# A change to a kernel

A Trainium2 kernel in raw Bass. Each change is traced through the code before it is run; then its result is given, and at the end why.

## The inputs

From the reference program:

~~~python
D_MODEL = 1024
BATCH = 1
SEQ = 512
DEPTH = 1
HEAD_DIM = 64
DIL_GROUPS = ((128, 1), (512, 4), (2048, 16))
HEADS_PER_GROUP = 4
N_HEADS_A = HEADS_PER_GROUP * len(DIL_GROUPS)
MAX_WINDOW = 2048
N_HEADS_B = 8
QBLOCK = 128
REL_BUCKETS = 32
REL_MAX_DIST = 2048
N_EXPERTS = 64
TOP_K = 8
D_EXPERT = 256
D_SHARED = 256
ROUTE_SCALE = 2.5
TOKEN_BLOCK = 128
EPS = 1e-6
WIDTH_A = 3 * N_HEADS_A * HEAD_DIM
WIDTH_B = 3 * N_HEADS_B * HEAD_DIM
D_IN = WIDTH_A + WIDTH_B + N_HEADS_B
OUT_A = HEADS_PER_GROUP * HEAD_DIM
OUT_B = N_HEADS_B * HEAD_DIM
kernel_name = "hybrid_dilated_fox_moe_block"
_drawn_inputs = setup_inputs
def setup_inputs(seed: int = 0) -> dict:
    key = jax.random.key(seed)
    ks = jax.random.split(key, 24)
    nrm = lambda k, shape, scale: jax.random.normal(k, shape, jnp.float32) * scale
    D = D_MODEL
    return {
        "x": nrm(ks[0], (BATCH, SEQ, D), 1.0),
        "g_mix": 1.0 + nrm(ks[1], (D,), 0.02),
        "w_in": nrm(ks[2], (D, D_IN), D ** -0.5),
        "q_norm_a": 1.0 + nrm(ks[3], (HEAD_DIM,), 0.02),
        "k_norm_a": 1.0 + nrm(ks[4], (HEAD_DIM,), 0.02),
        "q_norm_b": 1.0 + nrm(ks[5], (HEAD_DIM,), 0.02),
        "k_norm_b": 1.0 + nrm(ks[6], (HEAD_DIM,), 0.02),
        "rel_bias": nrm(ks[7], (REL_BUCKETS, N_HEADS_A), 0.5),
        "b_forget": 3.0 + nrm(ks[8], (N_HEADS_B,), 0.5),
        "w_gate": nrm(ks[9], (D, 2 * D), D ** -0.5),
        "b_gate": nrm(ks[10], (2 * D,), 0.02),
        "w_proj_a": nrm(ks[11], (OUT_A, D), OUT_A ** -0.5),
        "w_proj_b": nrm(ks[12], (OUT_B, D), OUT_B ** -0.5),
        "w_out": nrm(ks[13], (D, D), D ** -0.5),
        "g_ffn": 1.0 + nrm(ks[14], (D,), 0.02),
        "w_router": nrm(ks[15], (D, N_EXPERTS), D ** -0.5),
        "router_bias": nrm(ks[16], (N_EXPERTS,), 0.01),
        "w_gate_e": nrm(ks[17], (N_EXPERTS, D, D_EXPERT), D ** -0.5),
        "w_up_e": nrm(ks[18], (N_EXPERTS, D, D_EXPERT), D ** -0.5),
        "w_down_e": nrm(ks[19], (N_EXPERTS, D_EXPERT, D), D_EXPERT ** -0.5),
        "w_gate_s": nrm(ks[20], (D, D_SHARED), D ** -0.5),
        "w_up_s": nrm(ks[21], (D, D_SHARED), D ** -0.5),
        "w_down_s": nrm(ks[22], (D_SHARED, D), D_SHARED ** -0.5),
    }
def setup_inputs(seed=0):
    import zlib
    import numpy as np
    out = dict(_drawn_inputs(seed))
    spreads = {}
    factors = {'q_norm_a': 3.041,
     'k_norm_a': 3.919,
     'b_gate': 5.398,
     'q_norm_b': 2.934,
     'k_norm_b': 2.737}
    for name, (base, spread) in spreads.items():
        noise = np.random.default_rng([zlib.crc32(name.encode()), seed]).standard_normal(out[name].shape)
        drawn = base * np.exp(spread * noise) if base else spread * noise
        out[name] = __import__('jax').numpy.asarray(drawn.astype(out[name].dtype))
    for name, factor in factors.items():
        out[name] = (out[name] * factor).astype(out[name].dtype)
    return out
~~~

## The kernel

This version passes the check below. Parts that the changes do not touch are left out, as marked.

~~~python
import math
from contextlib import ExitStack
import numpy as np
import concourse.bass as bass
from concourse import mybir
P = 128
HEAD_DIM = 64
DIL_GROUPS = ((128, 1), (512, 4), (2048, 16))
HEADS_PER_GROUP = 4
REL_BUCKETS, REL_MAX_DIST = 32, 2048
TOP_K = 8
ROUTE_SCALE = 2.5
EPS = 1e-6
MASKED = -1e30
# ... lines 15 to 18 left out
SEQ = 512
DIST = SEQ + P
def layer(nc, x, g_mix, w_in, q_norm_a, k_norm_a, q_norm_b, k_norm_b, rel_bias, b_forget, w_gate, b_gate,
# ... lines 22 to 24 left out
    ALU, ACT, AX = mybir.AluOpType, mybir.ActivationFunctionType, mybir.AxisListType
    E, D, F = w_gate_e.shape
    N = x.shape[1]
    x_rows, out_rows = x[0], out[0]
    NT, ND, NF = N // P, D // P, F // P
    HG = HEADS_PER_GROUP
    NG = len(DIL_GROUPS)
    HA, HB = HG * NG, b_forget.shape[0]
    WA, WB = HA * HEAD_DIM, HB * HEAD_DIM
    COLS = 512
# ... lines 35 to 38 left out
    ITEMS = SH + E
# ... lines 40 to 45 stand in the diff
    NCHUNK = NIN + 2 * D // COLS
    A_UNITS, B_UNITS, G_UNITS = 5 * NT, NIN * NT, NIN * NT + 2 * D // P
    O_UNITS = G_UNITS + D // COLS * NT
# ... lines 49 to 71 stand in the diff
        uses[bank] += 1
# ... lines 73 to 75 left out
    for n in range(A_UNITS):
        if makes_qk(n - 1):
# ... lines 78 to 88 stand in the diff
                number(("cq",), 1)
# ... lines 90 to 97 stand in the diff
    ctx = ExitStack()
    with ctx:
        def sb(name, shape, dt=f32):
            return ctx.enter_context(nc.sbuf_tensor(name, shape, dt))
        def sem(name):
            return ctx.enter_context(nc.semaphore(name))
# ... lines 104 to 108 left out
        gains = sb("gains", [P, 4])
        bforget = sb("bforget", [HB, 1])
        relb = sb("relb", [REL_BUCKETS + 1, HA])
        frow = sb("frow", [P, NT, HB])
        minus_half = sb("minus_half", [P, HB])
# ... lines 114 to 119 stand in the diff
        gate = sb("gate", [P, 4])
        idxg = [sb(f"idxg{i}", [P, 1], u32) for i in range(4)]
# ... lines 122 to 124 left out
        KB = 256
        arena = sb("arena", [P, 121 * KB])
        w_lo = sb("w_lo", [P, RING, N], mybir.dt.float32r)
        with ExitStack() as split_ctx:
            hT_hi, hT_lo, w_hi = (split_ctx.enter_context(nc.sbuf_tensor(name, [P, blocks, N], mybir.dt.float32r))
                                  for name, blocks in (("hT_hi", ND), ("hT_lo", ND), ("w_hi", RING)))
        arena_x = sb("arena_x", [P, 56 * KB])
        def at(kb, cols):
            a, k = (arena, kb) if kb < 121 else (arena_x, kb - 121)
            return a[:, int(k * KB):int(k * KB) + cols]
# ... lines 135 to 151 stand in the diff
        fx, fa, fe, fl = (arena[0:HB, (88 + 2 * i) * KB:(88 + 2 * i) * KB + N] for i in range(4))
        table_b = arena[0:REL_BUCKETS + 1, 96 * KB:96 * KB + NG * DIST]
        vec = arena[0:HG, 96 * KB + NG * DIST:96 * KB + 2 * NG * DIST]
        sq_x = at(113, D)
# ... lines 156 to 164 stand in the diff
        sq_h = at(88, D)
        hn = at(72, NT * D).rearrange("p (t d) -> p t d", t=NT)
# ... lines 167 to 180 left out
        sel, rep, M, gt, gres = (at(16 + i, NT * E).rearrange("p (t e) -> p t e", t=NT) for i in range(5))
# ... lines 182 to 185 left out
        bank = [ctx.enter_context(nc.psum_tensor(f"bank{i}", [P, 512], f32)) for i in range(8)]
        psD, psS, psT, psV = bank[0:2], bank[2:5], bank[5:7], bank[7]
# ... lines 188 to 192 left out
        chunk_in = [sem(f"chunk_in{i}") for i in range(2)]
# ... lines 194 to 199 stand in the diff
        squared, mean_ready, rnorm_ready = sem("squared"), sem("mean_ready"), sem("rnorm_ready")
# ... lines 201 to 204 left out
        tr_ready = [sem(f"tr_ready{i}") for i in range(2)]
        tr_used = [sem(f"tr_used{i}") for i in range(2)]
        scores_psum, scores_ready, exp_ready = sem("scores_psum"), sem("scores_ready"), sem("exp_ready")
        scores_added = sem("scores_added")
        pv_psum, y_norm = sem("pv_psum"), sem("y_norm")
# ... lines 210 to 239 left out
        def chunk_cols(c):
            return in_chunks[c][2] + (HB if c == VA_LAST else 0) if c < NIN else COLS
        def chunk_landed(c):
            return 16 * (c + 1 + (1 if c >= VA_LAST else 0))
        def raw_of(c, j):
# ... lines 245 to 256 stand in the diff
            for t in range(NT):
# ... lines 258 to 264 left out
            def load_half(c, i):
                cols = in_chunks[c][2] if c < NIN else COLS
                if c < NIN:
                    src = w_in[:, in_chunks[c][1]:in_chunks[c][1] + cols].rearrange("(p j) c -> p j c", p=P)
                elif c < NCHUNK:
                    src = w_gate[:, (c - NIN) * COLS:(c - NIN + 1) * COLS].rearrange("(p j) c -> p j c", p=P)
                else:
                    src = w_out[:, (c - NCHUNK) * COLS:(c - NCHUNK + 1) * COLS].rearrange("(j p) c -> p j c", p=P)
                if c != NCHUNK:
                    after(sp, split_lo, ND * (c - 1) + HALF * (i + 1) if c else 0)
                sp.dma_start(raw[i + (2 if c >= NCHUNK else 0)][:, :, 0:cols], src[:, i * HALF:(i + 1) * HALF, :]).then_inc(chunk_in[i], 16)
                if c == VA_LAST:
                    c0 = 3 * WA + 3 * WB
                    src = w_in[:, c0:c0 + HB].rearrange("(p j) c -> p j c", p=P)
                    sp.dma_start(raw[i][:, :, cols:cols + HB], src[:, i * HALF:(i + 1) * HALF, :]).then_inc(chunk_in[i], 16)
# ... lines 280 to 284 left out
            for c, g in enumerate((q_norm_a, k_norm_a, q_norm_b, k_norm_b)):
                for half in range(2):
                    sp.dma_start(gains[half * HEAD_DIM:(half + 1) * HEAD_DIM, c:c + 1], g.rearrange("(d o) -> d o", o=1)).then_inc(gains_in, 16)
            load_chunk(1)
            sp.dma_start(bgateT[:], b_gate).then_inc(small_in, 16)
            sp.dma_start(gffnT[:], g_ffn.rearrange("(p j) -> p j", p=P)).then_inc(small_in, 16)
            sp.dma_start(rbias[:], router_bias.rearrange("(o e) -> o e", o=1).broadcast_to([P, E])).then_inc(small_in, 16)
            load_chunk(2)
            sp.wait_ge(vec_free, 2 * NG)
            for g in range(NG):
# ... lines 295 to 304 stand in the diff
            sp.dma_start(negc_dram, fe).then_inc(negc_stored, 16)
            for c in range(NIN - 1, NIN + 1):
                load_chunk(c)
            sp.wait_ge(scores_ready, UA)
# ... lines 309 to 317 stand in the diff
            for j in range(4):
                sp.dma_start(wpb[j], w_proj_b[j * P:(j + 1) * P, :]).then_inc(proj_in, 16)
# ... lines 320 to 330 stand in the diff
                t = (w_gate_e, w_up_e, w_down_e)[k]
                src = t[bass.ds(e, 1)].rearrange("o (p j) f -> p (o j) f", p=P)
                dst = (wgu[n][:, 0], wgu[n][:, 1], wd[n])[k]
                sp.dma_start(dst, src).then_inc(w_in_sem[n][k], 16)
# ... lines 335 to 455 left out
        def _(act):
            chain = [0]
            def link(ins):
                chain[0] += 1
                ins.then_inc(act_chain, 1)
                act.wait_ge(act_chain, chain[0])
# ... lines 462 to 469 left out
            def split_block(c, j):
# ... lines 471 to 473 left out
                else:
# ... lines 475 to 484 stand in the diff
                for b in range(2):
                    act.wait_ge(tr_used[b], t + 1)
                cols = slice(t * P, (t + 1) * P)
                nc.scalar.activation(hT_hi[:, :, cols], hT[:, :, cols], ACT.Copy).then_inc(hT_hi_ready, 1)
                for j in range((0, 0, 2, 5)[t], (0, 2, 5, ND)[t]):
                    split_block(0, j)
            def copy_qk(n):
                b, c = order[("qk", n)]
                act.wait_ge(tr_ready[b], c + 1)
                t = n % NT
                kind = unit_kind(n)
# ... lines 496 to 509 stand in the diff
# ... lines 510 to 512 left out
                if makes_qk(n):
                    after(act, summed, sq_count[0])
                    sq_count[0] += 1
                    square(sq[:, 0:COLS], ps[:])
# ... lines 517 to 522 stand in the diff
                    if kind == "vb":
                        act.wait_ge(negc_stored, 16)
                    dst = va[:, t, c0 - 2 * WA:c0 - 2 * WA + cols] if kind == "va" else vb[:, t, :]
                    if n // NT == VA_LAST:
                        nc.scalar.activation(frow[:, t, :], ps[:, cols:cols + HB], ACT.Copy)
                    nc.scalar.activation(dst, ps[:, 0:cols], ACT.Copy).then_inc(dense_used[n % 2], 1)
            def copy_p(key, dst):
                b, c = order[key]
                act.wait_ge(tr_ready[b], c + 1)
                w = dst.shape[1]
# ... lines 533 to 541 stand in the diff
                for s in range(2):
# ... lines 543 to 548 stand in the diff
            for n in range(A_UNITS):
                if n == A_UNITS - 1:
                    exp_a(0)
                dense(n)
# ... lines 553 to 568 stand in the diff
                if u == 2:
                    act.wait_ge(f_abs, 1)
                    nc.scalar.activation(fe, fa, ACT.Exp, scale=-1.0).then_inc(f_exp, 1)
                    act.wait_ge(f_exp, 1)
                    nc.scalar.activation(fl, fe, ACT.Ln, bias=1.0).then_inc(f_ln, 1)
            for v in range(1, UB + 1):
                act.wait_ge(pv_psum, UA + v - 1)
                copy_p(("pb", v - 1, 0), pT_b[:, 0, 0:tile_b(v - 1) + 1, :])
# ... lines 577 to 585 stand in the diff
# ... lines 586 to 669 left out
        def _(dve):
            chain = [0]
            def link(ins):
                chain[0] += 1
                ins.then_inc(dve_chain, 1)
                dve.wait_ge(dve_chain, chain[0])
            means = [0]
            def mean_of(dst, src, count):
# ... lines 678 to 683 stand in the diff
# ... lines 684 to 722 left out
            def forget_logits():
# ... lines 724 to 730 stand in the diff
# ... lines 731 to 739 left out
            def dense(n):
                mean_squares(n)
                over_norm(n)
            def mean_squares(n):
                for c, j in to_split(n):
                    split_block(c, j)
                if makes_qk(n):
                    s = n % 2
                    rows[0] += 1
                    dve.wait_ge(squared, NT + rows[0])
                    nc.vector.tensor_reduce(sumsq[:, s, :], sq[:, 0:COLS].rearrange("p (h d) -> p h d", d=HEAD_DIM), AX.X, ALU.add).then_inc(summed, 1)
                    dve.wait_ge(summed, rows[0])
                    nc.vector.tensor_scalar(mean[:, s, :], sumsq[:, s, :], 1.0 / HEAD_DIM, EPS, ALU.mult, ALU.add).then_inc(mean_ready, 1)
                    means[0] += 1
            def over_norm(n):
                if n is not None and makes_qk(n):
                    s = n % 2
                    dve.wait_ge(rnorm_ready, means[0])
                    if n >= 2 and makes_qk(n - 2):
                        b, c = order[("qk", n - 2)]
                        dve.wait_ge(tr_ready[b], c + 1)
                    nc.vector.tensor_tensor(qkrow[s].rearrange("p (h d) -> p h d", d=HEAD_DIM), psD[s][:].rearrange("p (h d) -> p h d", d=HEAD_DIM),
                                            rnorm[:, s, :].unsqueeze(2).broadcast_to([P, HB, HEAD_DIM]), ALU.mult).then_inc(dense_used[s], 1)
            def copy_p(key, dst):
# ... lines 764 to 793 stand in the diff
                dve.wait_ge(pv_psum, UA + v - 1)
# ... lines 795 to 812 left out
# ... lines 813 to 857 stand in the diff
# ... lines 858 to 1037 left out
        def _(pe):
            def transposes(key, parts):
                b, c = order[key]
                after(pe, tr_used[b], c)
                for n, (src, k) in enumerate(parts):
                    last = nc.tensor.transpose(psT[b][0:src.shape[1], n * P:n * P + k], src, ident[0:k, 0:k])
                last.then_inc(tr_ready[b], 1)
# ... lines 1045 to 1053 left out
            for t in range(NT):
# ... lines 1055 to 1058 left out
                for b in range(2):
# ... lines 1060 to 1068 stand in the diff
                        pe.wait_ge(added, ND - 1 + n % 2)
# ... lines 1070 to 1074 left out
                    pe.wait_ge(split_lo, ND * c + j + 1)
# ... lines 1076 to 1125 stand in the diff
                after(pe, scores_ready, UA + v)
                for c0 in range(0, w, 2 * P):
                    c1 = min(c0 + 2 * P, w)
                    for s, h in enumerate(heads_b(v)):
                        rows = slice(s * HEAD_DIM, (s + 1) * HEAD_DIM)
# ... lines 1131 to 1156 left out
            for u in range(1, UA + 1):
                if u < UA:
                    scores_a(u)
                else:
                    for b in range(2):
# ... lines 1162 to 1172 stand in the diff
# ... lines 1173 to 1179 left out
            for v in range(1, UB + 1):
# ... lines 1181 to 1183 left out
                for s in range(2):
# ... lines 1185 to 1196 stand in the diff
            for m in range(ND):
# ... lines 1198 to 1205 stand in the diff
                    last = nc.tensor.matmul(psS[m % 2][:], wpb[j][:, m * P:(m + 1) * P], yTb[:, j, :], start=(j == 0), stop=(j == 3))
# ... lines 1207 to 1343 left out
    tiles = SEQ // P
# ... lines 1345 to 1359 left out
    for g, (window, step) in enumerate(DIL_GROUPS):
# ... lines 1361 to 1379 left out
~~~

## The check

Each version is built for the chip and then run in the instruction-level simulator with its race detector on. The run must end, and the outputs must be finite and agree with the reference within bounds. A version can fail by a data race, a semaphore race, a deadlock, NaN or inf, wrong values, a read of memory that it has not written, or a refusal by the build. The simulator fills memory that was never written with NaN and refuses most reads of bytes that still belong to an earlier tile.

## Change 1, to the kernel above

~~~diff
--- before.py
+++ after.py
@@ -40,6 +40,7 @@
     hn_dram = nc.dram_tensor("hn_dram", [N, D], f32, kind="Internal").ap()
     vec_dram = nc.dram_tensor("vec_dram", [HA, DIST], f32, kind="Internal")
     negc_dram = nc.dram_tensor("negc_dram", [HB, N], f32, kind="Internal").ap()
+    share_dram = nc.dram_tensor("share_dram", [HG, NG, N], f32, kind="Internal")
     in_chunks = [("qk", 0, COLS), ("qk", COLS, COLS), ("qk", 2 * COLS, COLS), ("va", 3 * COLS, COLS),
                  ("va", 4 * COLS, 3 * WA - 4 * COLS), ("qb", 3 * WA, WB), ("kb", 3 * WA + WB, WB), ("vb", 3 * WA + 2 * WB, WB)]
     NIN = len(in_chunks)
@@ -49,23 +50,23 @@
     unit_kind = lambda n: in_chunks[n // NT][0] if n < B_UNITS else "gate"
     makes_qk = lambda n: 0 <= n < B_UNITS and unit_kind(n) in ("qk", "qb", "kb")
     VA_LAST = 4
-    UA, UB = HG * NT, HB * 2
-    def key_blocks_a(u):
-        i = u % NT
-        return [(0 if g else max(0, i - 1), i + 1) for g in range(NG)]
+    UA, UB = HG // 2 * NT, HB // 2 * NT
+    def tile_a(u):
+        return u % NT
     def blocks_a(u):
-        return [(g, b) for g, (b0, b1) in enumerate(key_blocks_a(u)) for b in range(b0, b1)]
+        return [(0, tile_a(u) - 1)][:tile_a(u)] + [(g, tile_a(u)) for g in range(NG)]
+    def first_col_a(u):
+        return P * (NG + 1 - len(blocks_a(u)))
     def tile_b(v):
         return (0, NT - 1, 1, NT - 2)[v % NT]
     def heads_b(v):
         return (2 * (v // NT), 2 * (v // NT) + 1)
     def width_b(v):
         return P * (tile_b(v) + 1)
-    SPREAD = (B_UNITS - A_UNITS) * ND // UA
-    def spread(u):
-        return [divmod(A_UNITS * ND + k, ND) for k in range(SPREAD * (u - 1), SPREAD * u)]
-    def finishes(u):
-        return ([n for n, j in spread(u) if j == ND - 1] + [None])[0] if u else None
+    def dense_beside(u):
+        k = B_UNITS - A_UNITS
+        return range(A_UNITS + k * (u - 1) // UA, A_UNITS + k * u // UA)
+    stats_turned, STAT_BANK = {1: (0, 1), 2: (2,), 4: (3, 4), 5: (5,)}, (0, 1, 0, 0, 1, 0)
     uses, order = [0, 0], {}
     def number(key, bank):
         order[key] = (bank, uses[bank])
@@ -78,11 +79,11 @@
             number(("qk", n - 1), n % 2)
     for u in range(UA + 1):
         if u >= 1:
-            for r in range(-(-len(blocks_a(u - 1)) // 4)):
-                number(("pa", u - 1, r), r % 2)
-            n = finishes(u)
-            if n is not None and makes_qk(n - 1):
-                number(("qk", n - 1), 1)
+            for s in range(2):
+                number(("pa", u - 1, s), s)
+            for n in dense_beside(u):
+                if makes_qk(n - 1):
+                    number(("qk", n - 1), 1)
             if u == 1:
                 number(("f",), 0)
             if u == 5:
@@ -90,8 +91,8 @@
     for v in range(1, UB + 1):
         for r in range(2):
             number(("pb", v - 1, r), r)
-    for r in range(2):
-        number(("y", r), r)
+        for k in stats_turned.get(v, ()):
+            number(("st", k), STAT_BANK[k])
     for t in range(NT):
         for b in range(2):
             number(("h", t, b), b)
@@ -114,6 +115,8 @@
         sumsq = sb("sumsq", [P, 2, HB]); mean = sb("mean", [P, 2, HB]); rnorm = sb("rnorm", [P, 2, HB])
         rowmax = sb("rowmax", [P, 2, 2]); negmax = sb("negmax", [P, 2, 2]); rowsum = sb("rowsum", [P, 2, 2]); rowinv = sb("rowinv", [P, 2, 2])
         cq = sb("cq", [P, NT, HB])
+        rowmax_a = sb("rowmax_a", [P, 2, 2, NG + 1])
+        negmax_a, rowsum_a = sb("negmax_a", [P, NG, NT, HG]), sb("rowsum_a", [P, NG, NT, HG])
         turn = sb("turn", [16, 1])
         cmax = sb("cmax", [P, 1]); over = sb("over", [P, ROUNDS]); oround = sb("oround", [P, 1]); rounds_i = sb("rounds_i", [P, 1], i32)
         gsum = sb("gsum", [P, NT]); ginv = sb("ginv", [P, NT]); m8 = sb("m8", [P, NT, 8])
@@ -135,17 +138,16 @@
         raw = [at(8 * i, ND // 2 * COLS).rearrange("p (j c) -> p j c", j=ND // 2) for i in range(4)]
         qTa, kTa = (at(k, HA // 2 * N).rearrange("p (h t) -> p h t", h=HA // 2) for k in (16, 28))
         va = at(40, NT * WA).rearrange("p (t c) -> p t c", t=NT)
-        bias_near = at(52, HG * 2 * P).rearrange("p (h u) -> p h u", h=HG)
-        bias_far = at(56, (HA - HG) * N).rearrange("p (h u) -> p h u", h=HA - HG)
+        bias_a = at(52, HG * (NG + 1) * P).rearrange("p (h u) -> p h u", h=HG)
+        yT_a = at(60, 2 * NG * N).rearrange("p (w g t) -> p w g t", w=2, g=NG)
         qTb, kTb = (at(k, HB // 2 * N).rearrange("p (h t) -> p h t", h=HB // 2) for k in (72, 80))
         vb = at(88, NT * WB).rearrange("p (t c) -> p t c", t=NT)
-        sc_a = [at(96 + 5 * i, 10 * P) for i in range(2)]
-        pT_a = at(106, 10 * P).rearrange("p (b q) -> p b q", q=P)
+        sc_a = [at(96 + 4 * i, 2 * (NG + 1) * P).rearrange("p (s c) -> p s c", s=2) for i in range(2)]
+        pT_a = at(104, 2 * (NG + 1) * P).rearrange("p (s b q) -> p s b q", s=2, q=P)
         sc_b = [at(96 + 4 * i, 2 * N) for i in range(2)]
         pT_b = at(104, 2 * N).rearrange("p (s b q) -> p s b q", s=2, q=P)
         sq = at(111, COLS)
         qkrow = [at(113 + 2 * i, COLS) for i in range(2)]
-        yrow_a = at(117, NT * HG * HEAD_DIM).rearrange("p (t c) -> p t c", t=NT)
         xin = [at(16 + 4 * i, D) for i in range(NT)]
         xn = [at(32 + 4 * i, D) for i in range(2)]
         hT = at(72, ND * N).rearrange("p (j t) -> p j t", j=ND)
@@ -156,9 +158,12 @@
         negc = at(16, HB * N).rearrange("p (h t) -> p h t", h=HB)
         yTb = at(32, 4 * N).rearrange("p (j t) -> p j t", j=4)
         gates = at(40, 2 * D // P * N).rearrange("p (m t) -> p m t", m=2 * D // P)
-        wpa = [at(k, D) for k in (108, 112)]
+        share = arena[0:HG, 108 * KB:108 * KB + NG * N].rearrange("h (g t) -> h g t", g=NG)
+        total, part, least = (arena[0:HG, (114 + 2 * i) * KB:(114 + 2 * i) * KB + N] for i in range(3))
+        share_b = at(108, 2 * NG * N).rearrange("p (w g t) -> p w g t", w=2, g=NG)
+        wpa = [at(k, D) for k in (110, 116)]
         wpb = [at(4 * i, D) for i in range(4)]
-        yTa = at(72, 2 * N).rearrange("p (j t) -> p j t", j=2)
+        yTa = [at(k, N) for k in (108, 114)]
         merged = [at(84 + 2 * i, N) for i in range(2)]
         gated = [at(88 + 2 * i, N) for i in range(2)]
         x1 = [at(k, D) for k in (32, 36, 92, 117)]
@@ -194,6 +199,9 @@
         split_hi, split_lo, half_used = sem("split_hi"), sem("split_lo"), sem("half_used")
         hT_hi_ready, hT_lo_ready = sem("hT_hi_ready"), sem("hT_lo_ready")
         merged_hi = sem("merged_hi")
+        bias_masked, share_ready, share_stored, combined = sem("bias_masked"), sem("share_ready"), sem("share_stored"), sem("combined")
+        share_in = [sem(f"share_in{w}") for w in range(2)]
+        apart_ready, apart_exp = sem("apart_ready"), sem("apart_exp")
         vec_free, vec_stored, bias_in = sem("vec_free"), sem("vec_stored"), sem("bias_in")
         vec_psum, negc_ready, negc_stored = sem("vec_psum"), sem("negc_ready"), sem("negc_stored")
         negc_in = [sem(f"negc_in{i}") for i in range(4)]
@@ -245,12 +253,16 @@
             return raw[j // HALF + (2 if c >= NCHUNK else 0)][:, j % HALF, 0:chunk_cols(c)]
         def split_of(t, c, j):
             return t[:, (ND * c + j) % RING, 0:chunk_cols(c)]
+        def in_token_order(g, by_token, by_tile):
+            r, tiles = ((1, NT), (4, 4), (16, 16))[g]
+            by_tile = by_tile.rearrange("p (r m) -> p r m", r=tiles)[:, :, ::-1]
+            by_token = by_token.rearrange("p (m r) -> p r m", r=r) if g else by_token.rearrange("p (r m) -> p r m", r=tiles)
+            return by_token, by_tile
         def to_split(n):
             c, t = n // NT + 1, n % NT
             if c == NCHUNK or c >= NCHUNK + D // COLS:
                 return []
             return [(c, j) for j in ({0: (0, 1), 1: (2, 3), NT - 1: range(HALF, ND)}.get(t, ()))]
-        yTa_turned = (tr_ready[order[("y", 1)][0]], order[("y", 1)][1] + 1)
         block = ctx.enter_context(nc.Block())
         @block.sync
         def _(sp):
@@ -295,10 +307,12 @@
                 sp.dma_start(vec_dram.ap()[g * HG:(g + 1) * HG], vec[:, g * DIST:(g + 1) * DIST]).then_inc(vec_stored, 16)
             load_chunk(3)
             sp.wait_ge(vec_stored, 16 * NG)
-            for head in range(HA):
-                w = 2 * P if head < HG else N
-                toeplitz = bass.AP(vec_dram, head * DIST + N - w, [[1, P], [1, w]])
-                sp.dma_start(bias_near[:, head, :] if head < HG else bias_far[:, head - HG, :], toeplitz).then_inc(bias_in, 16)
+            sp.wait_ge(bias_masked, 1)
+            sp.dma_start(bias_a[:, :, 0:2 * P], bass.AP(vec_dram, N - 2 * P, [[1, P], [DIST, HG], [1, 2 * P]])).then_inc(bias_in, 16)
+            sp.dma_start(bias_a[:, :, 2 * P:3 * P], bass.AP(vec_dram, HG * DIST, [[1, P], [DIST, HG], [1, P]])).then_inc(bias_in, 16)
+            for c in range(4):
+                sp.dma_start(bias_a[32 * c:32 * c + 32, :, 3 * P + 32 * c:3 * P + 32 * c + 32],
+                             bass.AP(vec_dram, 2 * HG * DIST, [[1, 32], [DIST, HG], [1, 32]])).then_inc(bias_in, 16)
             for c in range(4, NIN - 1):
                 load_chunk(c)
             sp.wait_ge(negc_ready, 1)
@@ -309,9 +323,18 @@
             sp.wait_ge(negc_stored, 16)
             for i in range(4):
                 sp.dma_start(negc[:, 2 * i:2 * i + 2, :], negc_dram[2 * i:2 * i + 2, :].rearrange("(o h) t -> o h t", o=1).broadcast_to([P, 2, N])).then_inc(negc_in[i], 16)
-            for c in range(NIN + 1, NCHUNK):
+            for c in range(NIN + 1, NCHUNK - 1):
                 load_chunk(c)
-            sp.wait_ge(pv_psum, UA)
+            load_half(NCHUNK - 1, 0)
+            sp.wait_ge(share_ready, 1)
+            sp.dma_start(share_dram.ap(), share).then_inc(share_stored, 16)
+            sp.wait_ge(share_stored, 16)
+            for w in range(2):
+                for h in range(2):
+                    src = bass.AP(share_dram, (2 * w + h) * NG * N, [[0, HEAD_DIM], [N, NG], [1, N]])
+                    sp.dma_start(share_b[h * HEAD_DIM:(h + 1) * HEAD_DIM, w], src).then_inc(share_in[w], 16)
+            load_half(NCHUNK - 1, 1)
+            sp.wait_ge(combined, 2)
             for j in range(2):
                 sp.dma_start(wpa[j], w_proj_a[j * P:(j + 1) * P, :]).then_inc(proj_in, 16)
             sp.wait_ge(split_lo, ND * NCHUNK)
@@ -320,11 +343,10 @@
             sp.wait_ge(scores_added, UA + UB)
             load_chunk(NCHUNK)
             sp.wait_ge(pv_psum, UA + UB)
-            sp.wait_ge(yTa_turned[0], yTa_turned[1])
-            for t in (2, 3):
+            for t in (2,):
                 sp.dma_start(x1[t], x_rows[t * P:(t + 1) * P, :]).then_inc(x1_in[t], 16)
             sp.wait_ge(proj_psum, ND)
-            for t in (0, 1):
+            for t in (0, 1, 3):
                 sp.dma_start(x1[t], x_rows[t * P:(t + 1) * P, :]).then_inc(x1_in[t], 16)
             load_chunk(NCHUNK + 1)
             def load_w(n, k, e):
@@ -475,10 +497,13 @@
                     after(act, half_used, c)
                 nc.scalar.activation(split_of(w_hi, c, j), raw_of(c, j), ACT.Copy).then_inc(split_hi, 1)
             def copy_vec(g):
+                step = (1, 4, 16)[g]
                 for h in range(2):
                     act.wait_ge(vec_psum, 2 * g + h + 1)
-                    nc.scalar.activation(vec[:, g * DIST + h * (DIST // 2):g * DIST + (h + 1) * (DIST // 2)], psS[h][0:HG, 0:DIST // 2],
-                                         ACT.Copy).then_inc(vec_free, 1)
+                    half = DIST // 2
+                    c0 = h * half // step
+                    found = psS[h][0:HG, step - 1:(half if h == 0 or g == 0 else N - half):step]
+                    nc.scalar.activation(vec[:, g * DIST + c0:g * DIST + c0 + found.shape[1]], found, ACT.Copy).then_inc(vec_free, 1)
             for t in range(NT):
                 if t >= 1:
                     copy_vec(t - 1)
@@ -496,14 +521,24 @@
                 cols = slice(t * P, (t + 1) * P)
                 src = psT[b][:].rearrange("p (h q) -> p h q", q=P)
                 if kind == "qk":
-                    p0 = 4 * (n // NT)
-                    cut = min(max(HA // 2 - p0, 0), 4)
-                    parts = [(0, qTa, p0, 0, cut), (1, kTa, p0 - HA // 2, cut, 4)]
+                    for i in range(2):
+                        pair = 4 * (n // NT) + 2 * i
+                        key, g = divmod(pair // 2, NG)
+                        dst, part = (qTa, kTa)[key][:, 2 * g:2 * g + 2, :], src[:, 2 * i:2 * i + 2, :]
+                        if g:
+                            r = (1, 4, 16)[g]
+                            m, width = P // r, N // r
+                            part = part.rearrange("p h (m r) -> p h r m", r=r)
+                            m0 = t * m if key else width - (t + 1) * m
+                            dst = dst.rearrange("p h (r m) -> p h r m", r=r)[:, :, :, m0:m0 + m]
+                            part = part if key else part[:, :, :, ::-1]
+                        else:
+                            dst = dst[:, :, cols]
+                            part = part if key else part[:, :, ::-1]
+                        last = nc.scalar.activation(dst, part, ACT.Copy, scale=gains[:, key:key + 1])
                 else:
-                    parts = [(2, qTb, 0, 0, 4)] if kind == "qb" else [(3, kTb, 0, 0, 4)]
-                parts = [x for x in parts if x[3] < x[4]]
-                for gain, dst, p0, a, z in parts:
-                    last = nc.scalar.activation(dst[:, p0 + a:p0 + z, cols], src[:, a:z, ::-1] if gain == 0 else src[:, a:z, :], ACT.Copy, scale=gains[:, gain:gain + 1])
+                    gain, dst = (2, qTb) if kind == "qb" else (3, kTb)
+                    last = nc.scalar.activation(dst[:, :, cols], src, ACT.Copy, scale=gains[:, gain:gain + 1])
                 last.then_inc(tr_used[b], 1)
             def dense(n):
                 kind, t, ps = unit_kind(n), n % NT, psD[n % 2]
@@ -517,6 +552,8 @@
                 elif kind == "gate":
                     m = n - B_UNITS
                     act.wait_ge(small_in, 16 * 3)
+                    if m >= 10:
+                        act.wait_ge(combined, 1 if m < 13 else 2)
                     nc.scalar.activation(gates[:, m, :], ps[:], ACT.Identity, bias=bgateT[:, m:m + 1]).then_inc(dense_used[n % 2], 1)
                 else:
                     _, c0, cols = in_chunks[n // NT]
@@ -533,9 +570,13 @@
                 nc.scalar.activation(dst, psT[b][:, 0:w * P].rearrange("p (b q) -> p b q", q=P), ACT.Copy).then_inc(tr_used[b], 1)
             def exp_a(u):
                 act.wait_ge(scores_ready, u + 1)
-                w = P * len(blocks_a(u))
-                nc.scalar.activation(sc_a[u % 2][:, 0:w], sc_a[u % 2][:, 0:w], ACT.Exp, bias=negmax[:, u % 2, 0:1],
-                                     accum_out=rowsum[:, u % 2, 0:1]).then_inc(exp_ready, 1)
+                i, c0 = tile_a(u), first_col_a(u)
+                for s in range(2):
+                    h = 2 * (u // NT) + s
+                    for g, (a, z) in enumerate(((c0, 2 * P), (2 * P, 3 * P), (3 * P, 4 * P))):
+                        last = nc.scalar.activation(sc_a[u % 2][:, s, a:z], sc_a[u % 2][:, s, a:z], ACT.Exp, bias=negmax_a[:, g, i, h:h + 1],
+                                                    accum_out=rowsum_a[:, g, i, h:h + 1])
+                last.then_inc(exp_ready, 1)
             def exp_b(v):
                 act.wait_ge(scores_ready, UA + v + 1)
                 w = width_b(v)
@@ -543,6 +584,11 @@
                     last = nc.scalar.activation(sc_b[v % 2][:, s * w:(s + 1) * w], sc_b[v % 2][:, s * w:(s + 1) * w], ACT.Exp,
                                                 bias=negmax[:, v % 2, s:s + 1], accum_out=rowsum[:, v % 2, s:s + 1])
                 last.then_inc(exp_ready, 1)
+            def turned_stat(k, dst):
+                b, c = order[("st", k)]
+                act.wait_ge(tr_ready[b], c + 1)
+                dst, src = in_token_order(k % NG, dst, psT[b][0:HG, :])
+                nc.scalar.activation(dst, src, ACT.Copy).then_inc(tr_used[b], 1)
             sq_count = [0]
             act.wait_ge(setup_done, 1)
             act.wait_ge(squared, NT)
@@ -553,16 +599,13 @@
                 if makes_qk(n - 1):
                     copy_qk(n - 1)
             for u in range(1, UA + 1):
-                nb = len(blocks_a(u - 1))
                 after(act, pv_psum, u - 1)
-                for r in range(0, -(-nb // 4), 2):
-                    copy_p(("pa", u - 1, r), pT_a[:, 4 * r:min(4 * r + 4, nb), :])
+                copy_p(("pa", u - 1, 0), pT_a[:, 0, 0:len(blocks_a(u - 1)), :])
                 if u < UA:
                     exp_a(u)
                 else:
                     exp_b(0)
-                n = finishes(u)
-                if n is not None:
+                for n in dense_beside(u):
                     dense(n)
                     if makes_qk(n - 1):
                         copy_qk(n - 1)
@@ -577,9 +620,11 @@
                 if v < UB:
                     exp_b(v)
                 dense(B_UNITS + v - 1)
-            b, c = order[("y", 1)]
-            act.wait_ge(tr_ready[b], c + 1)
-            nc.scalar.activation(yTa[:, 1, :].rearrange("p (t q) -> p t q", q=P), psT[b][:].rearrange("p (t q) -> p t q", q=P)[:, :, ::-1], ACT.Copy).then_inc(tr_used[b], 1)
+                if v == 1:
+                    turned_stat(1, share[:, 1, :])
+                if v == 3:
+                    act.wait_ge(apart_ready, 1)
+                    nc.scalar.activation(share, share, ACT.Exp, scale=-1.0).then_inc(apart_exp, 1)
             act.wait_ge(dense_used[0], G_UNITS // 2)
             act.wait_ge(dense_used[1], G_UNITS // 2)
             for m in range(ND):
@@ -678,6 +723,10 @@
                 means[0] += 1
                 nc.vector.tensor_scalar(dst, src, 1.0 / count, EPS, ALU.mult, ALU.add).then_inc(mean_ready, 1)
                 dve.wait_ge(rnorm_ready, means[0])
+            nc.vector.memset(bias_a[:, :, 3 * P:4 * P], MASKED)
+            for g, (a, z) in ((1, (P, 2 * P)), (2, (32, 64))):
+                last = nc.vector.memset(vec[:, g * DIST + a:g * DIST + z], MASKED)
+            last.then_inc(bias_masked, 1)
             nc.vector.memset(relb[REL_BUCKETS:REL_BUCKETS + 1, :], 1.0)
             nc.vector.memset(ones_b[:], 1.0).then_inc(ones_set, 1)
             dve.wait_ge(const_in, 32)
@@ -724,7 +773,8 @@
                 b, c = order[("f",)]
                 dve.wait_ge(tr_ready[b], c + 1)
                 dve.wait_ge(forget_in, 16)
-                nc.vector.tensor_scalar(fx, psT[b][0:HB, :], bforget[:, 0:1], None, ALU.add).then_inc(tr_used[b], 1)
+                nc.vector.tensor_scalar(fx.rearrange("h (m r) -> h r m", r=16), psT[b][0:HB, :].rearrange("h (r m) -> h r m", r=16), bforget[:, 0:1],
+                                        None, ALU.add).then_inc(tr_used[b], 1)
                 dve.wait_ge(tr_used[b], c + 1)
                 nc.vector.scalar_tensor_tensor(fa, fx, -1.0, fx, ALU.mult, ALU.max).then_inc(f_abs, 1)
             def forget_sums():
@@ -764,30 +814,72 @@
                 b, c = order[key]
                 dve.wait_ge(tr_ready[b], c + 1)
                 nc.vector.tensor_copy(dst, psT[b][:, 0:dst.shape[1] * P].rearrange("p (b q) -> p b q", q=P)).then_inc(tr_used[b], 1)
-            def maxima(buf, n, sizes):
-                c0 = 0
-                for s, w in enumerate(sizes):
-                    last = nc.vector.reduce_max(rowmax[:, n % 2, s:s + 1], buf[:, c0:c0 + w], AX.X)
-                    c0 += w
-                link(last)
-                nc.vector.tensor_scalar(negmax[:, n % 2, 0:len(sizes)], rowmax[:, n % 2, 0:len(sizes)], -1.0, None, ALU.mult).then_inc(scores_ready, 1)
             def add_a(u):
-                h, i = u // NT, u % NT
+                c0 = first_col_a(u)
                 dve.wait_ge(scores_psum, u + 1)
                 if u >= 2:
                     dve.wait_ge(pv_psum, u - 1)
-                c0 = 0
-                for g, (b0, b1) in enumerate(key_blocks_a(u)):
-                    w = P * (b1 - b0)
-                    u0 = P * (b0 - i) + N - P
-                    row = bias_far[:, (g - 1) * HG + h, :] if g else bias_near[:, h, :]
-                    u0 -= 0 if g else N - 2 * P
-                    last = nc.vector.tensor_tensor(sc_a[u % 2][:, c0:c0 + w], psS[g][:, 0:w], row[:, u0:u0 + w], ALU.add)
-                    c0 += w
+                for s in range(2):
+                    last = nc.vector.tensor_tensor(sc_a[u % 2][:, s, c0:4 * P], psS[s][:, c0:4 * P], bias_a[:, 2 * (u // NT) + s, c0:4 * P], ALU.add)
                 last.then_inc(scores_added, 1)
             def max_a(u):
                 dve.wait_ge(scores_added, u + 1)
-                maxima(sc_a[u % 2], u, [P * len(blocks_a(u))])
+                i, w, c0 = tile_a(u), u // NT, first_col_a(u)
+                most = rowmax_a[:, u % 2]
+                link(nc.vector.reduce_max(most[:, :, c0 // P:], sc_a[u % 2][:, :, c0:4 * P].rearrange("p s (b k) -> p s b k", k=P), AX.X))
+                if c0 == 0:
+                    link(nc.vector.tensor_tensor(most[:, :, 1:2], most[:, :, 0:1], most[:, :, 1:2], ALU.max))
+                nc.vector.tensor_scalar(negmax_a[:, :, i, 2 * w:2 * w + 2].rearrange("p g s -> p s g"), most[:, :, 1:], -1.0, None,
+                                        ALU.mult).then_inc(scores_ready, 1)
+            def rows_a(u):
+                dve.wait_ge(pv_psum, u + 1)
+                i, w = tile_a(u), u // NT
+                v = psV[:, 0:NG * P].rearrange("p (g q) -> p g q", g=NG)
+                nc.vector.tensor_copy(yT_a[:, w, 0, i * P:(i + 1) * P], v[:, 0, ::-1])
+                nc.vector.tensor_copy(yT_a[:, w, 1, i::4], v[:, 1, ::-1])
+                nc.vector.tensor_copy(yT_a[:, w, 2, :].rearrange("p (m r) -> p r m", r=16)[:, 4 * i:4 * i + 4, :],
+                                      v[:, 2, :].rearrange("p (r m) -> p r m", r=4)[:, :, ::-1]).then_inc(y_norm, 1)
+            def turned_stat(k):
+                b, c = order[("st", k)]
+                dve.wait_ge(tr_ready[b], c + 1)
+                return in_token_order(k % NG, share[:, k % NG, :], psT[b][0:HG, :]), tr_used[b]
+            def share_step(v):
+                if v == 1:
+                    (dst, src), used = turned_stat(0)
+                    nc.vector.tensor_copy(dst, src).then_inc(used, 1)
+                if v == 2:
+                    (dst, src), used = turned_stat(2)
+                    nc.vector.tensor_copy(dst, src).then_inc(used, 1)
+                    dve.wait_ge(used, order[("st", 2)][1] + 1)
+                    b, c = order[("st", 1)]
+                    dve.wait_ge(tr_used[b], c + 1)
+                    link(nc.vector.tensor_tensor(least, share[:, 0, :], share[:, 1, :], ALU.min))
+                    link(nc.vector.tensor_tensor(least, least, share[:, 2, :], ALU.min))
+                if v == 3:
+                    nc.vector.tensor_tensor(share, share, least.unsqueeze(1).broadcast_to([HG, NG, N]), ALU.subtract).then_inc(apart_ready, 1)
+                if v == 4:
+                    dve.wait_ge(apart_exp, 1)
+                    for k, dst in ((3, total), (4, part)):
+                        (e, l), used = turned_stat(k)
+                        dst, _ = in_token_order(k % NG, dst, dst)
+                        nc.vector.tensor_tensor(dst, e, l, ALU.mult).then_inc(used, 1)
+                        dve.wait_ge(used, order[("st", k)][1] + 1)
+                    link(nc.vector.tensor_tensor(total, total, part, ALU.add))
+                if v == 5:
+                    (e, l), used = turned_stat(5)
+                    dst, _ = in_token_order(2, part, part)
+                    nc.vector.tensor_tensor(dst, e, l, ALU.mult).then_inc(used, 1)
+                    dve.wait_ge(used, order[("st", 5)][1] + 1)
+                    link(nc.vector.tensor_tensor(total, total, part, ALU.add))
+                    link(nc.vector.reciprocal(total, total))
+                if v == 6:
+                    nc.vector.tensor_tensor(share, share, total.unsqueeze(1).broadcast_to([HG, NG, N]), ALU.mult).then_inc(share_ready, 1)
+                if v in (8, 9):
+                    w = v - 8
+                    dve.wait_ge(share_in[w], 32)
+                    link(nc.vector.tensor_tensor(yT_a[:, w], yT_a[:, w], share_b[:, w], ALU.mult))
+                    link(nc.vector.tensor_tensor(yT_a[:, w, 0, :], yT_a[:, w, 0, :], yT_a[:, w, 1, :], ALU.add))
+                    nc.vector.tensor_tensor(yTa[w], yT_a[:, w, 0, :], yT_a[:, w, 2, :], ALU.add).then_inc(combined, 1)
             def add_b(v):
                 dve.wait_ge(scores_psum, UA + v + 1)
                 dve.wait_ge(negc_in[v // NT], 16)
@@ -813,45 +905,38 @@
             rows = [0]
             for n in range(A_UNITS):
                 if n == A_UNITS - 1:
-                    dve.wait_ge(bias_in, 16 * HA)
+                    dve.wait_ge(bias_in, 16 * 6)
                     add_a(0)
                     max_a(0)
                 dense(n)
             for u in range(1, UA + 1):
                 add, find_max, w = (add_a, max_a, u) if u < UA else (add_b, max_b, 0)
                 add(w)
-                nb = len(blocks_a(u - 1))
-                if nb > 4:
-                    copy_p(("pa", u - 1, 1), pT_a[:, 4:min(8, nb), :])
-                over_norm(finishes(u - 1))
+                copy_p(("pa", u - 1, 1), pT_a[:, 1, 0:len(blocks_a(u - 1)), :])
+                over_norm(dense_beside(u - 1)[-1] if u > 1 else None)
                 find_max(w)
-                dve.wait_ge(exp_ready, u)
-                link(nc.vector.reciprocal(rowinv[:, (u - 1) % 2, 0:1], rowsum[:, (u - 1) % 2, 0:1]))
-                if finishes(u) is not None:
-                    mean_squares(finishes(u))
+                for n in dense_beside(u):
+                    mean_squares(n)
+                    if n != dense_beside(u)[-1]:
+                        over_norm(n)
                 if u in (1, 3, 5):
                     (forget_logits, forget_sums, forget_turned)[u // 2]()
                 if u == UA:
                     scale_b(0)
-                dve.wait_ge(pv_psum, u)
-                h, i = (u - 1) // NT, (u - 1) % NT
-                nc.vector.tensor_scalar(yrow_a[:, i, h * HEAD_DIM:(h + 1) * HEAD_DIM], psV[:, 0:HEAD_DIM], rowinv[:, (u - 1) % 2, 0:1], None,
-                                        ALU.mult).then_inc(y_norm, 1)
+                rows_a(u - 1)
             for v in range(1, UB + 1):
                 if v < UB:
                     add_b(v)
                 copy_p(("pb", v - 1, 1), pT_b[:, 1, 0:tile_b(v - 1) + 1, :])
                 if v < UB:
                     max_b(v)
-                dense(B_UNITS + v - 1)
                 if v < UB:
                     scale_b(v)
+                dense(B_UNITS + v - 1)
+                share_step(v)
                 dve.wait_ge(pv_psum, UA + v)
                 i = tile_b(v - 1)
                 nc.vector.tensor_copy(yTb[:, (v - 1) // NT, i * P:(i + 1) * P], psV[:, 0:P]).then_inc(yTb_ready, 1)
-            b, c = order[("y", 0)]
-            dve.wait_ge(tr_ready[b], c + 1)
-            nc.vector.tensor_copy(yTa[:, 0, :].rearrange("p (t q) -> p t q", q=P), psT[b][:].rearrange("p (t q) -> p t q", q=P)[:, :, ::-1]).then_inc(tr_used[b], 1)
             def low_merged(m):
                 dve.wait_ge(merged_hi, m + 1)
                 nc.vector.tensor_tensor(hT_lo[:, m, :], merged[m % 2], hT_hi[:, m, :].bitcast(f32), ALU.subtract).then_inc(merged_ready, 1)
@@ -1060,9 +1145,16 @@
                     transposes(("x", t, b), [(xn[t % 2][:, j::ND], P) for j in range(b * ND // 2, (b + 1) * ND // 2)])
             for b in range(2):
                 pe.wait_ge(tr_used[b], NT)
-            def dense_step(n, j):
+            def stationary_of(h, j, t, g):
+                if g == 1:
+                    return h[:, j, t::4]
+                if g == 2:
+                    return h[:, j, :].rearrange("p (m r) -> p r m", r=16)[:, 4 * t:4 * t + 4, :]
+                return h[:, j, t * P:(t + 1) * P]
+            def dense_step(n, j, part=0):
                 c, t = n // NT, n % NT
-                if j == 0:
+                halved = c == VA_LAST - 1
+                if j == 0 and part == 0:
                     if n < G_UNITS:
                         after(pe, dense_used[n % 2], n // 2)
                     elif n < G_UNITS + 2:
@@ -1076,50 +1168,55 @@
                 if n == G_UNITS:
                     pe.wait_ge(merged_ready, j + 1)
                 w = [split_of(x, c, j) for x in (w_hi, w_lo)]
-                h = [x[:, j, :] for x in (hT_hi, hT_lo)]
+                g = 2 if c == VA_LAST else part
+                cols = slice(part * COLS // 2, (part + 1) * COLS // 2) if halved else slice(0, chunk_cols(c))
                 for k, (a, b) in enumerate(((0, 0), (0, 1), (1, 0))):
                     if B_UNITS <= n < G_UNITS:
-                        left, right = w[a][:, t * P:(t + 1) * P], h[b]
+                        left, right = w[a][:, t * P:(t + 1) * P], (hT_hi, hT_lo)[b][:, j, :]
                     else:
-                        left, right = h[a][:, t * P:(t + 1) * P], w[b]
-                    last = nc.tensor.matmul(psD[n % 2][:, 0:chunk_cols(c)], left, right, start=(j == 0 and k == 0), stop=(j == ND - 1 and k == 2))
+                        left, right = stationary_of((hT_hi, hT_lo)[a], j, t, g), w[b][:, cols]
+                    last = nc.tensor.matmul(psD[n % 2][:, cols], left, right, start=(j == 0 and k == 0), stop=(j == ND - 1 and k == 2))
+                if halved and part == 0:
+                    return
                 if t == NT - 1 and j == HALF - 1:
                     last.then_inc(half_used, 1)
                 if j == ND - 1:
                     last.then_inc(dense_ready, 1)
             def dense(n):
-                for j in range(ND):
-                    dense_step(n, j)
+                for part in range(2 if n // NT == VA_LAST - 1 else 1):
+                    for j in range(ND):
+                        dense_step(n, j, part)
             def transpose_qk(n):
                 pe.wait_ge(qkrow_done(n)[0], qkrow_done(n)[1])
                 transposes(("qk", n), [(qkrow[n % 2][:, i * P:(i + 1) * P], P) for i in range(4)])
             def qkrow_done(n):
                 return dense_used[n % 2], n // 2 + 1
             def scores_a(u):
-                h, i = u // NT, u % NT
+                i, w = tile_a(u), u // NT
                 after(pe, scores_ready, u)
-                for g, (b0, b1) in enumerate(key_blocks_a(u)):
-                    head = g * HG + h
-                    rows = slice(head % 2 * HEAD_DIM, (head % 2 + 1) * HEAD_DIM)
-                    last = nc.tensor.matmul(psS[g][:, 0:P * (b1 - b0)], qTa[rows, head // 2, i * P:(i + 1) * P],
-                                            kTa[rows, head // 2, b0 * P:b1 * P], start=True, stop=True)
+                for g in range(NG):
+                    c0, k0 = (first_col_a(u), max(i - 1, 0) * P) if g == 0 else ((1 + g) * P, i * P)
+                    c1 = (2 + g) * P
+                    for s in range(2):
+                        rows = slice(s * HEAD_DIM, (s + 1) * HEAD_DIM)
+                        last = nc.tensor.matmul(psS[s][:, c0:c1], qTa[rows, 2 * g + w, i * P:(i + 1) * P], kTa[rows, 2 * g + w, k0:k0 + c1 - c0],
+                                                start=True, stop=True)
                 last.then_inc(scores_psum, 1)
             def transpose_pa(u):
                 pe.wait_ge(exp_ready, u + 1)
-                nb = len(blocks_a(u))
-                for r in range(-(-nb // 4)):
-                    transposes(("pa", u, r), [(sc_a[u % 2][:, b * P:(b + 1) * P], P) for b in range(4 * r, min(4 * r + 4, nb))])
+                for s in range(2):
+                    transposes(("pa", u, s), [(sc_a[u % 2][:, s, c0:c0 + P], P) for c0 in range(first_col_a(u), 4 * P, P)])
             def weighted_a(u):
-                h = u // NT
-                found = blocks_a(u)
-                for r in range(-(-len(found) // 4)):
-                    b, c = order[("pa", u, r)]
+                for s in range(2):
+                    b, c = order[("pa", u, s)]
                     pe.wait_ge(tr_used[b], c + 1)
                 after(pe, y_norm, u)
+                found = blocks_a(u)
                 for n, (g, b) in enumerate(found):
-                    head = g * HG + h
-                    last = nc.tensor.matmul(psV[:, 0:HEAD_DIM], pT_a[:, n, :], va[:, b, head * HEAD_DIM:(head + 1) * HEAD_DIM],
-                                            start=(n == 0), stop=(n == len(found) - 1))
+                    for s in range(2):
+                        head = g * HG + 2 * (u // NT) + s
+                        last = nc.tensor.matmul(psV[s * HEAD_DIM:(s + 1) * HEAD_DIM, g * P:(g + 1) * P], va[:, b, head * HEAD_DIM:(head + 1) * HEAD_DIM],
+                                                pT_a[:, s, n, :], start=(n == 0 or g > 0), stop=(g > 0 or b == tile_a(u)))
                 last.then_inc(pv_psum, 1)
             def scores_b(v):
                 i, w = tile_b(v), width_b(v)
@@ -1162,11 +1259,10 @@
                         pe.wait_ge(tr_used[b], last_use(("qk",), b))
                     scores_b(0)
                 transpose_pa(u - 1)
-                for n, j in spread(u):
-                    dense_step(n, j)
-                n = finishes(u)
-                if n is not None and makes_qk(n - 1):
-                    transpose_qk(n - 1)
+                for n in dense_beside(u):
+                    dense(n)
+                    if makes_qk(n - 1):
+                        transpose_qk(n - 1)
                 if u == 1:
                     for b in range(2):
                         pe.wait_ge(dense_used[b], A_UNITS // 2)
@@ -1185,12 +1281,11 @@
                     c0 = s * width_b(v - 1)
                     transposes(("pb", v - 1, s), [(sc_b[(v - 1) % 2][:, c0 + b * P:c0 + (b + 1) * P], P) for b in range(tile_b(v - 1) + 1)])
                 dense(B_UNITS + v - 1)
+                for k in stats_turned.get(v, ()):
+                    stat = (negmax_a, rowsum_a)[k // NG]
+                    pe.wait_ge(exp_ready, UA)
+                    transposes(("st", k), [(stat[:, k % NG, t, :], P) for t in range(NT)])
                 weighted_b(v - 1)
-            for r in range(2):
-                transposes(("y", r), [(yrow_a[:, t, r * P:(r + 1) * P], P) for t in range(NT)])
-            def y_turned(r):
-                b, c = order[("y", r)]
-                pe.wait_ge(tr_used[b], c + 1)
             for b in range(2):
                 pe.wait_ge(dense_used[b], G_UNITS // 2)
             pe.wait_ge(proj_in, 16 * 6)
@@ -1198,8 +1293,8 @@
                 after(pe, added, m - 1)
                 for j in range(2):
                     if m == 0:
-                        y_turned(j)
-                    nc.tensor.matmul(psD[m % 2][:], wpa[j][:, m * P:(m + 1) * P], yTa[:, j, :], start=(j == 0), stop=(j == 1))
+                        pe.wait_ge(combined, j + 1)
+                    nc.tensor.matmul(psD[m % 2][:], wpa[j][:, m * P:(m + 1) * P], yTa[j], start=(j == 0), stop=(j == 1))
                 for j in range(4):
                     if m == 0 and j == 0:
                         pe.wait_ge(yTb_ready, UB)
~~~

### Trace

1. Hunks in order.
 - `share_dram` is added.
 - UA, UB become 8 and 16. `tile_a`, `blocks_a`, `first_col_a`, `dense_beside` and `stats_turned` replace the old maps.
 - The bank numbering gains "st" keys and loses "y".
 - New tiles `rowmax_a`, `negmax_a`, `rowsum_a`.
 - The arena is re-cut: `bias_a`, `yT_a`, `sc_a`, `pT_a`, `share`, `total/part/least`, `share_b`, `wpa`, `yTa`.
 - Eight semaphores are added.
 - SP: six bias DMAs, the share store and loads, a new order of wpa and x1 loads.
 - ACT: strided `copy_vec`, class-ordered `copy_qk`, gate waits, per-group `exp_a`, `turned_stat`.
 - DVE: masked memsets, `fx` permuted, `add_a/max_a/rows_a`, `share_step`.
 - PE: `stationary_of`, the halved chunk, paired scores, transposed weighted sums, "st" transposes.

2. Arena sums, in KiB per partition. `bias_a` is 2048 columns, 52..60. `yT_a` is 3072, 60..72. `sc_a` takes 96..104 and `pT_a` 104..108. `share` 108..114 overlaps `sq` (111..113) and `qkrow[0]` (113..115). Is either still live? `dense_beside` gives [20], [21,22], [23], [24,25], [26], [27,28], [29], [30,31], so the last q/k unit, 27, is squared and transposed at u=6. The share writes start at v=1, behind `tr_ready` of later PE work. Closed.

3. `share_b` 108..120 covers `share` and `total/part/least`. SP waits `share_ready`, incremented by the last reader of `total`, then `share_stored`. `yTa` at 108 and 114 covers only the g=0 part of each half, consumed by a linked multiply. `wpa` at 110 and 116 waits `combined` 2. x1[3] at 117 overlaps wpa[1], and its load waits `proj_psum, ND`. No overlap remains unordered.

4. Gates at 40+2m reach `yT_a` from m=10. `yT_a[:,0]` is m=10..12 and `yT_a[:,1]` m=13..15, matching `combined, 1 if m < 13 else 2`. These are raised at v=8 and v=9, while m=10 comes at v=11. Does SP reach the share loads in time? `load_half(11,0)` waits split_lo 8*10+4=84, reached in DVE `dense(37)` at v=6, which stands before `share_step(6)`. `load_half(11,1)` waits 88, reached at v=8 in `dense(39)`, after the share loads are issued and before `share_step(8)`. No cycle.

5. Query and key order. For g=1, r=4, m=32, width=128: keys go to m0=32t, queries to 128-32(t+1), reversed. For g=2, m=8, width=32. Pair index 4c+2i gives pair//2 in 0..5 and `divmod(...,3)` gives key and group. `scores_a` reads pair 2g+w, and V uses head g*4+2w+s. V rows follow `stationary_of`: part 0 is group 0 in token order, part 1 is `t::4`, chunk 4 is class order for 16 classes. The forget columns share chunk 4, and `fx` is rewritten from "(r m)" to "(m r)". The indices agree.

6. Bias. Vector index x means distance 511-x. Step 4 keeps columns 3,7,...,319 (80) and 3,...,191 (48): 128 values at distance 4(127-k). Step 16 keeps 20+12=32. The bias reads indices p+u up to 254 for g=1 and 62 for g=2; memsets cover 128..255 and 32..63. Values reaching the scores are therefore written. `bias_in` counts 1+1+4=6, and the memset of the diagonal block is ordered by `bias_masked`.

7. PSUM. `scores_a` fills psS[0] and psS[1] from different row groups into different banks. `weighted_a` writes partitions 0..63 and 64..127 of psV. For tile 1 the blocks are (0,0),(0,1),(1,1),(2,1): n=0 starts, n=1 adds, and g=1,2 each start once. Does a later start spoil group 0? The Trainium skill's PSUM page says the flag clears bits over bank and quadrants, not data, and group 0 has already finished. Closed.

8. Combination. `negmax_a` is minus the maximum, `least` its minimum, so Exp with scale -1 gives exp(max_g - max). Products with `rowsum_a` sum to `total`, and the share is e/total. Same-engine read-after-write: v=1's `share[:,0]` is covered by the bank-0 `used` wait at v=2, and `total` and `part` have links or `used` waits. `yT_a` from `rows_a` raises `y_norm`; the DVE re-reads it at v=8, after several `pv_psum` waits. The PE wait on `y_norm` before `weighted_b` is in left-out lines.

9. Bank numbers of "st": v=1 uses banks 0 and 1, v=2 bank 0, v=4 banks 0 and 1, v=5 bank 0, numbered after the two "pb" keys. PE issues the pb transposes, dense, then the statistics. Mixed ACT and DVE increments of `tr_used` are serialised, because each next transpose waits for the previous count. Order agrees.

10. The vec store remains `vec[:, g * DIST:(g + 1) * DIST]`, 640 columns per group. Who writes them all? Formerly `copy_vec` wrote two halves of 320. Now g=0 writes 640. g=1 gets 128 from ACT and 128 from memset, so columns 256..639 are unwritten. g=2 gets 32+32, so 64..639 are unwritten.

11. Could another name have written those bytes earlier? `vec` lies at 96+7.5=103.5 up to 111, partitions 0..3. Early printed tenants are raw[0] and raw[1] (0..16), xin/xn (16..40), bias_a (52..60), hT (72..88), table_b (up to 103.5) and sq_x (113..117). `sc_a` and `pT_a` come later, after `bias_in`. None covers g=1 at 256 onward or g=2 at 64 onward. So the second and third vec DMAs read never-written bytes, on every schedule.

12. Does NaN reach an output? The bias DMAs read only the written indices of step 6, so the copied NaN stays in unread parts of `vec_dram`. The fault is the read itself; if plain copies of such bytes are tolerated, nothing downstream suffers.

13. Weighing: layout, counts, waits and arithmetic close. The certain departure is the full-row vec store after the strided copy shrank what is written. The check lists a read of memory that was never written as a failure, and this read comes early. The likely result is a refusal at that DMA; the remaining chance of passing rests on the check ignoring unread copies.

Verdict before the run: it reads memory that it has not written, or goes out of bounds (chance of passing: 42 in 100).

### Result

The version was refused by the build.

~~~text
AssertionError: matmul: the stationary operand (lhsT) lowers to [[4096, 128], [1, 4], [16, 32]], which must be a [K, M] pattern with exactly one free dimension (got 3 dims including the partition dim); slice or rearrange lhsT so its free dims merge (the compiler back end: "RHS AP can only have one free dimension")
  line 1122, in layer: @block.tensor
  line 1251, in _: dense(n)
  line 1188, in dense: dense_step(n, j, part)
  line 1178, in dense_step: last = nc.tensor.matmul(psD[n % 2][:, cols], left, right, start=(j == 0 and k == 0), stop=(j == ND - 1 and k == 2))
~~~

## Trying a fix

The build refuses the `left` operand of `dense_step`. In `[[4096, 128], [1, 4], [16, 32]]`, 4096 is the partition step, and four adjacent classes of 32 tokens with step 16 follow: the `g == 2` view that `stationary_of` introduced. Those two free dims cannot merge. Chunk `VA_LAST` alone takes that view; `t::4` has one free dim. A repair needs one step through 128 tokens containing whole classes: tokens `t::4` hold classes t, t+4, t+8, t+12. Queries, keys, forget logits, statistics and results must share that order, with bias masked except every fourth relative position. Four 32-column float32r matmuls would rest on column tiles unused here. The mask also needs `vec` filled behind the strided values; filling both strided rows closes step 11's unwritten read.

~~~diff
--- before.py
+++ after.py
@@ -255,5 +255,5 @@
             return t[:, (ND * c + j) % RING, 0:chunk_cols(c)]
         def in_token_order(g, by_token, by_tile):
-            r, tiles = ((1, NT), (4, 4), (16, 16))[g]
+            r, tiles = ((1, NT), (4, 4), (4, 4))[g]
             by_tile = by_tile.rearrange("p (r m) -> p r m", r=tiles)[:, :, ::-1]
             by_token = by_token.rearrange("p (m r) -> p r m", r=r) if g else by_token.rearrange("p (r m) -> p r m", r=tiles)
@@ -311,7 +311,5 @@
             sp.dma_start(bias_a[:, :, 0:2 * P], bass.AP(vec_dram, N - 2 * P, [[1, P], [DIST, HG], [1, 2 * P]])).then_inc(bias_in, 16)
             sp.dma_start(bias_a[:, :, 2 * P:3 * P], bass.AP(vec_dram, HG * DIST, [[1, P], [DIST, HG], [1, P]])).then_inc(bias_in, 16)
-            for c in range(4):
-                sp.dma_start(bias_a[32 * c:32 * c + 32, :, 3 * P + 32 * c:3 * P + 32 * c + 32],
-                             bass.AP(vec_dram, 2 * HG * DIST, [[1, 32], [DIST, HG], [1, 32]])).then_inc(bias_in, 16)
+            sp.dma_start(bias_a[:, :, 3 * P:4 * P], bass.AP(vec_dram, 2 * HG * DIST, [[1, P], [DIST, HG], [1, P]])).then_inc(bias_in, 16)
             for c in range(4, NIN - 1):
                 load_chunk(c)
@@ -498,5 +496,6 @@
                 nc.scalar.activation(split_of(w_hi, c, j), raw_of(c, j), ACT.Copy).then_inc(split_hi, 1)
             def copy_vec(g):
-                step = (1, 4, 16)[g]
+                step, put = ((1, 1), (4, 1), (16, 4))[g]
+                act.wait_ge(bias_masked, 1)
                 for h in range(2):
                     act.wait_ge(vec_psum, 2 * g + h + 1)
@@ -504,5 +503,6 @@
                     c0 = h * half // step
                     found = psS[h][0:HG, step - 1:(half if h == 0 or g == 0 else N - half):step]
-                    nc.scalar.activation(vec[:, g * DIST + c0:g * DIST + c0 + found.shape[1]], found, ACT.Copy).then_inc(vec_free, 1)
+                    into = vec[:, g * DIST:(g + 1) * DIST][:, put * (c0 + 1) - 1:put * (c0 + found.shape[1]):put]
+                    nc.scalar.activation(into, found, ACT.Copy).then_inc(vec_free, 1)
             for t in range(NT):
                 if t >= 1:
@@ -527,5 +527,5 @@
                         dst, part = (qTa, kTa)[key][:, 2 * g:2 * g + 2, :], src[:, 2 * i:2 * i + 2, :]
                         if g:
-                            r = (1, 4, 16)[g]
+                            r = (1, 4, 4)[g]
                             m, width = P // r, N // r
                             part = part.rearrange("p h (m r) -> p h r m", r=r)
@@ -724,6 +724,5 @@
                 nc.vector.tensor_scalar(dst, src, 1.0 / count, EPS, ALU.mult, ALU.add).then_inc(mean_ready, 1)
                 dve.wait_ge(rnorm_ready, means[0])
-            nc.vector.memset(bias_a[:, :, 3 * P:4 * P], MASKED)
-            for g, (a, z) in ((1, (P, 2 * P)), (2, (32, 64))):
+            for g, (a, z) in ((1, (P, DIST)), (2, (0, DIST))):
                 last = nc.vector.memset(vec[:, g * DIST + a:g * DIST + z], MASKED)
             last.then_inc(bias_masked, 1)
@@ -774,5 +773,5 @@
                 dve.wait_ge(tr_ready[b], c + 1)
                 dve.wait_ge(forget_in, 16)
-                nc.vector.tensor_scalar(fx.rearrange("h (m r) -> h r m", r=16), psT[b][0:HB, :].rearrange("h (r m) -> h r m", r=16), bforget[:, 0:1],
+                nc.vector.tensor_scalar(fx.rearrange("h (m r) -> h r m", r=4), psT[b][0:HB, :].rearrange("h (r m) -> h r m", r=4), bforget[:, 0:1],
                                         None, ALU.add).then_inc(tr_used[b], 1)
                 dve.wait_ge(tr_used[b], c + 1)
@@ -838,6 +837,5 @@
                 nc.vector.tensor_copy(yT_a[:, w, 0, i * P:(i + 1) * P], v[:, 0, ::-1])
                 nc.vector.tensor_copy(yT_a[:, w, 1, i::4], v[:, 1, ::-1])
-                nc.vector.tensor_copy(yT_a[:, w, 2, :].rearrange("p (m r) -> p r m", r=16)[:, 4 * i:4 * i + 4, :],
-                                      v[:, 2, :].rearrange("p (r m) -> p r m", r=4)[:, :, ::-1]).then_inc(y_norm, 1)
+                nc.vector.tensor_copy(yT_a[:, w, 2, i::4], v[:, 2, ::-1]).then_inc(y_norm, 1)
             def turned_stat(k):
                 b, c = order[("st", k)]
@@ -906,5 +904,5 @@
             for n in range(A_UNITS):
                 if n == A_UNITS - 1:
-                    dve.wait_ge(bias_in, 16 * 6)
+                    dve.wait_ge(bias_in, 16 * 3)
                     add_a(0)
                     max_a(0)
@@ -1147,8 +1145,6 @@
                 pe.wait_ge(tr_used[b], NT)
             def stationary_of(h, j, t, g):
-                if g == 1:
+                if g:
                     return h[:, j, t::4]
-                if g == 2:
-                    return h[:, j, :].rearrange("p (m r) -> p r m", r=16)[:, 4 * t:4 * t + 4, :]
                 return h[:, j, t * P:(t + 1) * P]
             def dense_step(n, j, part=0):
~~~

Both strided groups now give `left` one free dim. The third group's vector has values at 3, 7, ..., 127 and masks elsewhere, so p+u selects only distances divisible by 16. Three bias DMAs match the count of 48. `bias_masked` orders the fills before ACT's copies and the store. Building had stopped in the tensor block, so the large change was never simulated: another shape refusal, race or left-out dependence on class order remains the main risk. Chance of passing: 66 in 100.

The patched version passed the check.

The run confirms the single-step `t::4` view and the shared class order; the patched version was not run on a chip. The patch cures the fault for the check. It gives up the 16-class order and the four 32-column diagonal bias loads. The `vec` fills and the `bias_masked` wait, which would be enough at `g == 2` alone, were not tested alone. "A repair needs one step through 128 tokens" is too strict: the build asks for one free dim, and a stationary operand first copied into class order would have one too; that was not tried. "column tiles unused here" is too wide: `weighted_a` writes `psV[s * HEAD_DIM:(s + 1) * HEAD_DIM, ...]`, though not from float32r tiles.

## Why change 1 failed

The rule that decides the case is the build's own, as its message gives it: after the partition dimension, a stationary operand may have one free dimension. Two [step, count] pairs with counts above 1 merge only when the outer step equals the inner step times the inner count. Here that product is 16 * 32 = 512, while adjacent classes lie one element apart, so no lowering can join them.

Before the change `dense_step` took `h[a][:, t * P:(t + 1) * P]`, a plain slice with one free dimension of step 1. A strided slice such as `t::4` keeps one dimension too, so chunk 3, which comes earlier in the build, was accepted.

On a chip. The build refuses this version, so no program exists and nothing reaches a chip.

The trace in hindsight. Step 5 stopped short. It took `stationary_of` as a question of token order only and closed with "The indices agree". It noted "class order for 16 classes" but did not write out the steps and counts of the sliced view, nor ask whether a stationary operand may have two free dims. Step 13's "layout, counts, waits and arithmetic close" was therefore false for this operand, and so was its likely result.

Steps 10 to 13 put the forecast on the full-row store of `vec`. The refusal comes before any run, so no run showed whether the check objects to that store. The patched version fills columns P to DIST of group 1 and the whole row of group 2, so the store no longer reads unwritten columns.

Step 6 also missed that `sp.wait_ge(bias_masked, 1)` stands after the store that reads the masked columns of `vec`. Whether another chain orders the two in the failing version was not run. In the patched version `copy_vec` waits for `bias_masked` before it raises `vec_free`, for which SP waits before the store.

To carry over. When a change replaces a plain slice of a matmul's stationary operand by a rearranged one, write out its [step, count] pairs and check that the free dims merge into one, apart from checking that the indices are the right tokens.
